# A change to a kernel

A Trainium2 kernel in raw Bass. Each change is traced through the code before it is run; then its result is given, and at the end why.

## The inputs

From the reference program:

~~~python
D_MODEL = 1024
BATCH = 1
SEQ = 256
DEPTH = 2
GRID_W = 64
CTX_LEN = 256
EPS = 1e-6
MIX_WIDTH = D_MODEL
FOURIER_WIDTH = MIX_WIDTH // 4
N_FOURIER_HEADS = 4
FOURIER_HEAD_DIM = FOURIER_WIDTH // N_FOURIER_HEADS
POOL_WIDTH = MIX_WIDTH // 4
POOL_WINDOWS = (2, 4, 8, 16)
POOL_GROUP_DIM = POOL_WIDTH // len(POOL_WINDOWS)
ATTN_WIDTH = MIX_WIDTH // 2
HEAD_DIM = 128
N_Q_HEADS = ATTN_WIDTH // HEAD_DIM
N_KV_HEADS = 2
Q_PER_KV = N_Q_HEADS // N_KV_HEADS
KV_WIDTH = N_KV_HEADS * HEAD_DIM
ROPE_HALF = HEAD_DIM // 2
ROPE_THETA = 10000.0
Q_BLOCK = 128
F_OFF = 0
P_OFF = F_OFF + FOURIER_WIDTH
Q_OFF = P_OFF + POOL_WIDTH
K_OFF = Q_OFF + ATTN_WIDTH
V_OFF = K_OFF + KV_WIDTH
IN_WIDTH = V_OFF + KV_WIDTH
N_EXPERTS = 16
EC_CAPACITY_FACTOR = 2
EXPERT_FF = D_MODEL
CHUNK = 64
D_RWKV = D_MODEL // 2
RWKV_HEAD = 64
RWKV_HEADS = D_RWKV // RWKV_HEAD
LORA_W = 64
LORA_A = 64
LORA_V = 32
LORA_G = 160
RWKV_GN_EPS = 64e-5
D_MLSTM = D_MODEL // 2
MLSTM_HEADS = 4
CONV_W = 4
def setup_inputs(seed=0):
    out = dict(first_inputs(seed))
    for name, value in second_inputs(seed + 1).items():
        if name != "x":
            out[name + "_2"] = value
    return out
def setup_inputs(seed=0):
    import zlib
    import numpy as np
    out = dict(_drawn_inputs(seed))
    spreads = {}
    factors = {'norm1_g': 6.621,
     'norm2_g': 4.078,
     'q_norm_g': 8.0,
     'k_norm_g': 8.0,
     'rw_w_up_2': 3.898,
     'rw_a0_2': 3.094,
     'rw_k_k_2': 197.382,
     'rw_gn_w_2': 58.832,
     'rw_gn_b_2': 129.879,
     'vres_bias_2': 200.0,
     'ml_conv_b_2': 8.0,
     'ml_i_bias_2': 200.0,
     'ml_norm_w_2': 52.93,
     'ffn1_norm_2': 8.0,
     'rw_k_a_2': 3.926,
     'rw_r_k_2': 4.021,
     'vres_down_2': 8.0,
     'vres_up_2': 8.0,
     'ffn2_norm_2': 8.0}
    for name, (base, spread) in spreads.items():
        noise = np.random.default_rng([zlib.crc32(name.encode()), seed]).standard_normal(out[name].shape)
        drawn = base * np.exp(spread * noise) if base else spread * noise
        out[name] = __import__('jax').numpy.asarray(drawn.astype(out[name].dtype))
    for name, factor in factors.items():
        out[name] = (out[name] * factor).astype(out[name].dtype)
    return out
~~~

## The kernel

This version passes the check below. Parts that the changes do not touch are left out, as marked.

~~~python
from contextlib import ExitStack
import numpy as np
import concourse.bass as bass
from concourse import mybir
F32 = mybir.dt.float32
ALU = mybir.AluOpType
ACT = mybir.ActivationFunctionType
AX = mybir.AxisListType
P = 128
D = 1024
KC = D // P
SEQ = 256
TT = SEQ // P
DEPTH = 2
NE = 16
# ... lines 16 to 18 left out
HD = 128
NQ = 4
# ... lines 21 to 27 stand in the diff
TILE = KC * 512
D_FF = 2816
FC = D_FF // P
CH = 64
ZC = 48
# ... lines 33 to 36 left out
    def at(self, n):
        return self.base + n
class Steps:
# ... lines 40 to 44 left out
    def settle(self):
        if self.order.count > 0:
            self.eng.wait_ge(self.order.h, self.order.count)
# ... lines 48 to 50 left out
class Core:
    def __init__(self, nc, ctx):
        self.nc = nc
        self.signals = []
        def sig(name):
# ... lines 56 to 62 stand in the diff
        self.pe = sig("matmuls_ready")
        self.pe2 = sig("down_products_ready")
# ... lines 65 to 79 left out
        self.first = sig("conditioning_landed")
# ... lines 81 to 103 left out
        self.headed = sig("head_products")
        self.opened = sig("output_gate_ready")
# ... lines 106 to 116 left out
        self.chosen = sig("chosen_tokens_ready")
        self.shared = sig("token_shares_ready")
        self.gathered = sig("tokens_gathered")
        self.staged = sig("expert_inputs_ready")
        self.given = sig("shares_turned_and_read")
        self.scattered = sig("expert_outputs_scattered")
# ... lines 123 to 128 stand in the diff
        for s in self.signals:
            s.base = s.count
    def mark(self, ins, s):
        ins.then_inc(s.h, 1)
        s.count += 1
    def load(self, eng, loads, signal=None):
        signal = self.loaded if signal is None else signal
        for place, src in loads:
            eng.dma_start(place, src).then_inc(signal.h, 16)
            signal.count += 16
    def all_loaded(self, eng):
        eng.wait_ge(self.loaded.h, self.loaded.count)
    def place_tiles(self, allowed, opened, shut):
        free, self.home, self.turn, self.due = list(range(SLOTS)) + opened[0], [], [], {}
# ... lines 143 to 149 stand in the diff
                here = [s for s in free if s in allowed(n)]
                if not here:
                    break
                free.remove(here[0])
                loads[here[0]] += 1
                self.home.append(here[0])
                self.turn.append(loads[here[0]])
                self.due.setdefault(used, []).append(n)
    def slot(self, n):
# ... lines 159 to 165 stand in the diff
    def refill(self, sp, n0, count):
        for n in range(n0, n0 + count):
            if n + 1 in self.due:
                sp.wait_ge(self.used.h, n + 1)
                self.follow(sp, n)
    def arrived(self, pe, n):
        pe.wait_ge(self.landed[self.home[n]].h, 16 * self.turn[n])
# ... lines 173 to 179 left out
class Norm:
    def __init__(self, K, X, H, sq, gain, source, eps=EPS):
        self.K, self.X, self.H, self.sq, self.gain, self.source, self.eps = K, X, H, sq, gain, source, eps
        self.sum, self.var, self.r = K.tmp[:, 0:SEQ], K.tmp[:, SEQ:2 * SEQ], K.tmp[:, 2 * SEQ:3 * SEQ]
    def refresh(self, v, c):
        K, x = self.K, self.X[:, c, :]
# ... lines 186 to 191 left out
        K = self.K
# ... lines 193 to 208 left out
        K = self.K
# ... lines 210 to 213 left out
        K, sq = self.K, self.sq
# ... lines 215 to 220 left out
        K = self.K
# ... lines 222 to 224 left out
        K = self.K
# ... lines 226 to 228 left out
    def scalar_root(self, a_):
        K = self.K
        a_.wait_ge(K.turned.h, K.turned.at(1))
# ... lines 232 to 256 stand in the diff
    a_.wait_ge(K.dve.h, K.dve.at(2))
    K.mark(a_.activation(K.tmp[:, 512:512 + n], K.tmp[:, 512:512 + n], ACT.Sqrt), K.act)
def unit_tensor(K, pe, n, bank):
# ... lines 260 to 272 left out
def ada_product(K, pe, sil, n, bank):
    w = K.slot(n).rearrange("p (k f) -> p k f", k=KC)
    for k in range(KC):
        q = 32 * (k % 4)
        m = pe.matmul(K.PS[q:q + 32, bank, :], sil[:, k, :], w[:, k, :], start=k < 4, stop=k >= 4,
                      skip_group_check=True, tile_position=(0, q))
# ... lines 279 to 286 left out
def opening_stage(K, sil, cT, R, H, rows, bias, ada, gain, ga, first):
    nc, n0, N = K.nc, K.eaten, 4
    one = 1 if first else 0
    with nc.Block() as block:
        @block.sync
        def _(sp):
            K.refill(sp, n0, N)
        @block.scalar
        def _(a_):
            if first:
                a_.wait_ge(K.first.h, K.first.count)
                a_.wait_ge(K.dve2.h, K.dve2.at(1))
                K.mark(a_.activation(sil[:, :, 0:2], cT, ACT.Silu), K.act2)
                a_.wait_ge(K.tokens.h, K.tokens.count)
            unit_scalar_head(K, a_, R, H)
            for t in range(N):
                if t == 2:
                    unit_scalar_root(K, a_, 512)
                a_.wait_ge(K.used.h, n0 + t + 1)
                K.mark(a_.activation(rows[:, t * 512:(t + 1) * 512], K.PS[:, t % 2, :], ACT.Copy), K.act2)
# ... lines 307 to 323 left out
        def _(v):
            st = Steps(v, K.dve_order)
            if first:
                K.mark(v.memset(sil, 0.0), K.dve2)
                v.wait_ge(K.tokens.h, K.tokens.count)
            unit_vector(K, v, st, R, H, 512, 7)
            v.wait_ge(K.pe.h, K.pe.at(2))
            st(v.tensor_tensor(ada[:, 0:16, :], columns_of(K, 2, 0, 32), bc(bias[:, 0:16], 2, 2), ALU.add))
            st(v.tensor_scalar(ga, ada[:, 8:16, :], 1.0, None, ALU.add))
            st(v.tensor_tensor(ga, ga, bc(gain, 2, 2), ALU.mult))
    K.eaten += N
    K.end()
def heads_project_stage(K, H, n, ga, shift, sil, groups, loads, zero):
    nc, n0, tiles = K.nc, K.eaten, len(groups)
    jobs = [job for group in groups for job in group]
    with nc.Block() as block:
        @block.sync
        def _(sp):
            K.refill(sp, n0, tiles)
# ... lines 343 to 347 left out
        def made(eng, c):
            t, last, count = place_of[c]
            if last:
                eng.wait_ge(K.used.h, n0 + t + 1)
            else:
                eng.wait_ge(K.pe.h, K.pe.at(count))
# ... lines 354 to 389 left out
        def _(a_):
            for k in range(KC):
                K.mark(a_.activation(H[:, k, SEQ:2 * SEQ], H[:, k, SEQ:2 * SEQ], ACT.Identity, scale=ga[:, k, 1:2],
                                     bias=shift[:, k, 1:2]), K.odd)
            a_.wait_ge(K.dve2.h, K.dve2.at(1))
            K.load(a_, loads)
# ... lines 396 to 414 left out
def head_norm_rope_stage(K, x, sizes, gains, sq, turned, stat):
# ... lines 416 to 419 left out
    with K.nc.Block() as block:
        @block.scalar
        def _(a_):
            for h in range(half, heads):
                K.mark(a_.activation(sq[:, h, 0:sizes[h]], x[:, h, 0:sizes[h]], ACT.Square), K.act2)
            a_.wait_ge(K.dve.h, K.dve.at(2 * half + heads - half + 1))
            K.mark(a_.activation(stat[:, 0:nc_], stat[:, 32:32 + nc_], ACT.Sqrt), K.act)
        @block.tensor
        def _(pe):
            for i, (h, t) in enumerate(cols):
# ... lines 430 to 434 left out
                m = pe.matmul(K.PS[:, 0, i:i + 1], sq[:, h, t * P:(t + 1) * P], K.ones[:, 0:1], start=i == 0, stop=i == nc_ - 1,
                              skip_group_check=True)
# ... lines 437 to 473 left out
def attention_stage(K, q, k, v_, jobs, prob, probT, stat, mix, sil=None, rows=None, NA=0, sums=()):
    nc, n0 = K.nc, K.eaten
# ... lines 476 to 483 left out
    with nc.Block() as block:
# ... lines 485 to 522 left out
        def _(sp):
            K.refill(sp, n0, NA)
# ... lines 525 to 529 left out
        def _(v):
# ... lines 531 to 537 left out
            for i in range(n):
# ... lines 539 to 542 left out
                if i < NA:
                    v.wait_ge(K.used.h, n0 + i + 1)
# ... lines 545 to 622 left out
        def _(v):
            st = Steps(v, K.dve_order)
            v.wait_ge(K.pe.h, K.pe.at(1))
            K.mark(v.tensor_copy(G, K.PS[:, 0:2, :]), K.dve)
            v.wait_ge(K.pe.h, K.pe.at(2))
            K.mark(v.tensor_copy(Dp, K.PS[:, 2:4, 0:SEQ]), K.dve)
            v.wait_ge(K.pe.h, K.pe.at(3))
            K.mark(v.tensor_copy(Y, K.PS[:, 4:6, 0:SEQ]), K.dve)
            v.wait_ge(K.pe.h, K.pe.at(4))
            for c in range(2):
                st.go(v.tensor_scalar(mix[:, 2 + c, t0:t0 + SEQ], K.PS[:, 6, c * 256:(c + 1) * 256],
                                      W["pool_scale"][:, c:c + 1], None, ALU.mult))
            v.wait_ge(K.pe.h, K.pe.at(5))
            st(v.tensor_copy(mix[:, 0:2, t0:t0 + SEQ], K.PS[:, 7, :].rearrange("p (c t) -> p c t", c=2)))
    K.end()
def gather(pe, M, S, g, piece, bank):
    s, half = piece // 2, piece % 2
    for c in range(4):
        for t in range(TT):
            m = pe.matmul(bank[:, c * P:(c + 1) * P], M.Htm[:, s * TT + t, (4 * half + c) * P:(4 * half + c + 1) * P],
                          M.selr[g % 2][:, (t * S + s) * P:(t * S + s + 1) * P], start=c + t == 0, stop=c == 3 and t == TT - 1,
                          skip_group_check=True)
# ... lines 645 to 650 left out
def choose(K, st, v, M, S, g, codes):
    n, pick, chosen = S * TT, M.Pg[g % 2], M.selr[g % 2]
# ... lines 653 to 657 left out
    v.wait_ge(K.chosen.h, K.chosen.count)
# ... lines 659 to 662 left out
def mix_route_stage(K, mix, R, streams, ada, norm2, bias, sil, rows, wr, wr2, M):
    nc, n0, S = K.nc, K.eaten, streams
    n, nt = S * SEQ, S * TT
    shift, scale, gate2 = ada[:, 24:32, :], ada[:, 32:40, :], ada[:, 40:48, :]
    ga = K.ga2
# ... lines 668 to 672 left out
    work, place, code = (K.tmp[0:S * NE, 256 * j:256 * j + 256] for j in (1, 2, 3))
# ... lines 674 to 678 left out
    with nc.Block() as block:
        @block.sync
        def _(sp):
            K.refill(sp, n0, 4)
        @block.tensor
        def _(pe):
# ... lines 685 to 697 left out
            for c in range(KC):
# ... lines 699 to 707 left out
                if c == 0:
                    for k in range(KC):
                        m = pe.matmul(PR[0:2, 400:400 + NE], shift[:, k, :], wr[:, k, :], start=k == 0, stop=k == KC - 1,
                                      skip_group_check=True)
# ... lines 712 to 724 left out
            for i in range(TT):
                m = pe.matmul(PR[0:S * NE, i * P:(i + 1) * P], aff[:, i * S * NE:(i + 1) * S * NE], K.ident, start=i == 0, stop=i == TT - 1,
                              skip_group_check=True)
# ... lines 728 to 736 left out
            pe.wait_ge(K.chosen.h, K.chosen.at(1))
# ... lines 738 to 740 left out
        def _(a_):
# ... lines 742 to 760 left out
            for t in range(2):
                a_.wait_ge(K.used.h, n0 + 2 + t + 1)
# ... lines 763 to 769 left out
        def _(v):
# ... lines 771 to 777 left out
            for c in range(KC):
                if c % 4 < 3:
                    v.wait_ge(K.pe.h, K.pe.at(3 * (c // 4) + c % 4 + 1))
                else:
                    v.wait_ge(K.used.h, n0 + c // 4 + 1)
# ... lines 783 to 793 left out
            v.wait_ge(K.first.h, K.first.at(1))
# ... lines 795 to 801 left out
            v.wait_ge(K.first.h, K.first.at(2))
# ... lines 803 to 822 left out
            for piece in range(1, 2 * S, 2):
                v.wait_ge(K.pe2.h, K.pe2.at(piece + 1))
                for out, src, c, s in expert_columns(M, 0, piece, K.PS[:, piece, :]):
                    st.go(v.tensor_scalar(out, src, ga[:, c, s:s + 1], shift[:, c, s:s + 1], ALU.mult, ALU.add))
            st.settle()
# ... lines 828 to 834 stand in the diff
    def first(e):
        return n0 + (4 + 6 * (e - 1) if e else 0)
    def down(e):
        return n0 + 6 * NE - 2 if e == NE - 1 else first(e + 1) + 4
# ... lines 839 to 850 left out
        return [(g, p, 6 + p % 2) for p in range(a, b)]
# ... lines 852 to 858 stand in the diff
                n = first(e) + 2 * hf
                K.arrived(pe, n)
                K.arrived(pe, n + 1)
                w = [K.slot(n + j).rearrange("p (k f) -> p k f", k=KC) for j in range(2)]
# ... lines 863 to 877 left out
            def down_up(e):
# ... lines 879 to 882 left out
                if e >= 1:
# ... lines 884 to 889 stand in the diff
                        if k == KC - 1:
                            K.mark(m, K.used)
            added = 0
            for e in range(NE + 1):
# ... lines 894 to 905 left out
                for g, piece, i in gathers(e):
                    if g >= 2:
                        pe.wait_ge(K.chosen.h, K.chosen.at(g - 1))
# ... lines 909 to 911 left out
                for g, bank in turns(e):
                    if g >= 2:
                        pe.wait_ge(K.shared.h, K.shared.at(g - 1))
# ... lines 915 to 938 left out
        def _(a_):
# ... lines 940 to 943 left out
            def act_hidden(e):
                for hf in range(2):
                    a_.wait_ge(K.used.h, first(e) + 2 * hf + 2)
                    K.mark(a_.activation(hs[64:64 + S * CAP, hf, :], K.PS[0:S * CAP, hf, :], ACT.Silu), K.act)
            def act_out(e):
                a_.wait_ge(K.used.h, down(e) + 2)
# ... lines 950 to 965 left out
        def _(v):
# ... lines 967 to 971 left out
            def vector_out(e):
                v.wait_ge(K.used.h, down(e) + 2)
# ... lines 974 to 977 left out
            for e in range(NE + 1):
# ... lines 979 to 995 left out
                if e in (2, 6):
                    g = e // 4 + 2
                    if g == 3:
                        v.wait_ge(K.gathered.h, K.gathered.at(2 * S))
# ... lines 1000 to 1005 stand in the diff
    at, out = 0, {}
    for name, width in items:
        out[name] = (at, width)
        at += width
    return out, at
CONST1, N_CONST1 = columns([("ident", P), ("ones", P), ("rotT", P), ("pick", 2), ("dft_d", 256), ("cos", SEQ), ("sin", SEQ),
                            ("iota", CAP)])
# ... lines 1013 to 1019 stand in the diff
    ada, ga1, ga2 = K.small[:, 0:96].rearrange("p (j s) -> p j s", s=2), \
        K.small[:, 96:112].rearrange("p (j s) -> p j s", s=2), K.small[:, 112:128].rearrange("p (j s) -> p j s", s=2)
    sil = K.sil.rearrange("p (k s) -> p k s", k=KC)
    K.ga2 = ga2
    for layer in range(layers):
        last = layer == DEPTH - 1
        n_out = SEQ if last else 2 * SEQ
        streams = n_out // SEQ
        vec = K.vec[:, layer * N_VEC1:(layer + 1) * N_VEC1]
# ... lines 1029 to 1037 left out
        scr = A[:, 10240:12288]
        W = {"dft_n": A[:, 12288:13312].rearrange("p (i s t) -> p i s t", i=2, s=2),
# ... lines 1040 to 1043 left out
        loads = [(W["dft_n"], T["dft_n"]), (W["pool_m"], T["pool_m"]),
# ... lines 1045 to 1071 left out
        M = Arrays()
        M.Htm, M.hs, M.hT = A[:, 0:4096].rearrange("p (i f) -> p i f", i=4), A[:, 4096:5120].rearrange("p (h f) -> p h f", h=2), \
            A[:, 5120:5632].rearrange("p (k s) -> p k s", k=KC)
        M.Pg, M.selr, M.GT = (A[:, 5632:6144], A[:, 11264:11776]), (A[:, 11776:12288], A[:, 16384:16896]), (A[:, 10240:10752], A[:, 10752:11264])
        M.XS = [A[:, 12288 + 2048 * b:14336 + 2048 * b].rearrange("p (k e s) -> p k e s", k=KC, e=4) for b in range(2)]
        M.Y = [K.H[:, 2048 * b:2048 * b + 2048].rearrange("p (s f) -> p s f", s=2) for b in range(2)]
# ... lines 1078 to 1084 stand in the diff
NH = 8
NM = 4
NCH = SEQ // CH
# ... lines 1088 to 1094 stand in the diff
    up = scr[:, 2048:2560].rearrange("p (c t) -> p c t", c=2)
    BODY = 3
    LOOPS = (STEPS - 2) // BODY
    MEAN = 6
    with nc.Block() as block:
# ... lines 1100 to 1123 left out
        def add(pe, j, b, n, wait, first=False, last=False):
            wait(n)
            w = K.slot(n).rearrange("p (c f) -> p c f", c=4)[:, 0:2, :]
            for c in range(2):
                pe.wait_ge(K.dve.h, K.dve.at(0) + 2 * j + c + 1)
                for o in range(KC):
                    m = pe.matmul(K.PS[:, o // 2, (o % 2) * SEQ:(o % 2 + 1) * SEQ], w[:, c, o * P:(o + 1) * P], hid[:, b, c, :],
                                  start=first and c == 0 and o % 2 == 0, stop=last and c == 1 and o % 2 == 1,
                                  skip_group_check=True)
            m.then_inc(K.pe2.h, 1)
        @block.tensor
        def _(pe):
# ... lines 1136 to 1140 left out
            with pe.Fori(0, LOOPS) as i:
                def looped(n):
                    pe.wait_ge(K.landed[K.home[n]].h, 16 * i + 16 * K.turn[n])
# ... lines 1144 to 1149 left out
            pe.sem_inc(K.used.h, 2 * STEPS)
        @block.sync
        def _(sp):
            def hidden_used(j):
# ... lines 1154 to 1159 stand in the diff
            K.follow(sp, n0 + 1)
            add_used(0)
            K.follow(sp, n0 + 2)
            win, wout = K.ffn_src
            with sp.Fori(0, LOOPS - 1) as i:
                for b in range(BODY):
                    hidden_used(BODY * i + b + 2)
                    sp.dma_start(K.slot(n0 + 3 + 2 * b), win[bass.ds(BODY * i + b + 5, 1), :, :]
                                 .rearrange("o p f -> p (o f)")).then_inc(K.landed[K.home[n0 + 3 + 2 * b]].h, 16)
                    add_used(BODY * i + b + 1)
                    sp.dma_start(K.slot(n0 + 4 + 2 * b)[:, 0:2 * D], wout[bass.ds(BODY * i + b + 4, 1), :, :]
                                 .rearrange("o p f -> p (o f)")).then_inc(K.landed[K.home[n0 + 4 + 2 * b]].h, 16)
# ... lines 1172 to 1185 left out
        def _(a_):
            if not headed:
                N.scalar_head(a_)
            N.scalar_root(a_)
            silu(a_, 0)
            silu(a_, 1)
# ... lines 1192 to 1197 stand in the diff
                v.tensor_tensor(sg[:, c, :], K.PS[:, 4 + c, 0:SEQ], N.r, ALU.mult).then_inc(K.linear.h, 1)
                v.tensor_tensor(up[:, c, :], K.PS[:, 4 + c, SEQ:2 * SEQ], N.r, ALU.mult).then_inc(K.dve2.h, 1)
# ... lines 1200 to 1203 left out
        def _(v):
            st = Steps(v, K.dve_order)
            if not headed:
                N.vector_head(v)
            N.vector_sum(v, st, here=not headed)
            N.vector_turn(v, st, MEAN)
            N.ready(v)
            gate(v, 0, 0)
            gate(v, 1, 1)
            with v.Fori(0, LOOPS) as i:
                for b in range(BODY):
                    gate(v, BODY * i + b + 2, (b + 2) % 3)
# ... lines 1216 to 1226 left out
MIX_ORDER = [4 * t + j for t in MIX_TILES for j in range(4)][:-1]
def mixer_stage(K, N, Z, QK, loads, A, vc, causal, VF, layer):
    nc, n0, H = K.nc, K.eaten, N.H
    last = len(MIX_ORDER) - 1
    FIRST = (4, 5, 6, 7)
    MEAN = 0
    spare = (K.tmp[:, 3 * SEQ:4 * SEQ], K.sil, Z[:, ZC - 1, :])
    moved = [12, 13, 14] + list(range(12))
    rest, mu = K.small[:, 208:223], vc("mu")
    taps, w, bias = Z[:, 15:23, :], vc("conv_w"), vc("conv_b")
    rows = slice(32, 32 + NM)
    one, f, n, lf, F_, g, _, em = (A.rows[rows, k * SEQ:(k + 1) * SEQ] for k in range(8))
    M = A.M[rows, :]
# ... lines 1240 to 1242 left out
    def bank(p):
        return FIRST[p] if p < 4 else (1, 2, 3, 0)[p % 4]
    def made(eng, p):
        if p % 4 == 3 or p == last:
            eng.wait_ge(K.used.h, n0 + p // 4 + 1)
        else:
            eng.wait_ge(K.pe.h, K.pe.at(3 * (p // 4) + p % 4 + 1))
    with nc.Block() as block:
        @block.sync
        def _(sp):
            K.load(sp, loads)
            K.refill(sp, n0, len(MIX_TILES))
# ... lines 1255 to 1435 left out
        def _(v):
# ... lines 1437 to 1452 left out
            def decays(h):
                v.wait_ge(K.scored.h, K.scored.at(h + 1))
                if h >= 2:
                    v.wait_ge(K.headed.h, K.headed.at(h - 1))
# ... lines 1457 to 1463 left out
            def keep(h):
                v.wait_ge(K.headed.h, K.headed.at(h + 1))
# ... lines 1466 to 1480 left out
            for p, chunk in enumerate(MIX_ORDER):
# ... lines 1482 to 1555 left out
                if p == 31:
                    v.wait_ge(K.hturned.h, K.hturned.at(1))
                    v.wait_ge(K.opened.h, K.opened.at(1))
# ... lines 1559 to 1594 left out
                        st.go(v.tensor_tensor_scan(C[:, c, :], K.const("keep", CONST2), LD[:, c, :], 0.0, ALU.mult, ALU.add))
# ... lines 1596 to 1609 left out
            v.wait_ge(K.read.h, K.read.at(last + 1))
    K.eaten += len(MIX_TILES)
    K.end()
def out_stage(K, mix, N):
    nc, n0, R = K.nc, K.eaten, N.X
    with nc.Block() as block:
        @block.sync
        def _(sp):
            K.refill(sp, n0, 2)
        @block.tensor
        def _(pe):
            for t in range(2):
                K.arrived(pe, n0 + t)
                w = K.slot(n0 + t).rearrange("p (k f) -> p k f", k=KC)
                for j in range(4):
                    for k in range(KC):
                        m = pe.matmul(K.PS[:, 4 * t + j, 0:SEQ], w[:, k, j * P:(j + 1) * P], mix[:, k, :],
                                      start=k == 0, stop=k == KC - 1)
                    K.mark(m, K.pe if j < 3 else K.used)
        @block.vector
        def _(v):
            for c in range(KC):
                if c % 4 < 3:
                    v.wait_ge(K.pe.h, K.pe.at(3 * (c // 4) + c % 4 + 1))
                else:
                    v.wait_ge(K.used.h, n0 + c // 4 + 1)
                K.mark(v.tensor_tensor(R[:, c, :], K.PS[:, c, 0:SEQ], R[:, c, :], ALU.add), K.fresh)
                N.gained(v, c)
            v.wait_ge(K.scaled.h, K.scaled.at(KC))
        @block.scalar
        def _(a_):
            N.scalar_head(a_)
            a_.wait_ge(K.squared.h, K.squared.at(KC))
    K.eaten += 2
    K.end()
def final_stage(K, N, out):
    PIECES = 2
    per = KC // PIECES
    with K.nc.Block() as block:
        @block.vector
        def _(v):
            st = Steps(v, K.dve_order)
            N.vector_head(v)
            N.vector_turn(v, st, 4)
            v.wait_ge(K.scaled.h, K.scaled.at(KC))
            N.ready(v)
            for i in range(PIECES):
                h = N.H[:, i * per:(i + 1) * per, :]
                K.mark(v.tensor_tensor(h, h, bc(N.r, 1, per), ALU.mult), K.dve)
        @block.scalar
        def _(a_):
            N.scalar_head(a_)
            N.scalar_root(a_)
        @block.tensor
        def _(pe):
            for c in range(KC):
                pe.wait_ge(K.squared.h, K.squared.at(c + 1))
                m = pe.matmul(K.PS[:, 4, 0:SEQ], K.ones, N.sq[:, c, :], start=c == 0, stop=c == KC - 1)
            K.mark(m, K.mean)
        @block.sync
        def _(sp):
            for i in range(PIECES):
                sp.wait_ge(K.dve.h, K.dve.at(i + 1))
                sp.dma_start(out[:, i * per:(i + 1) * per, :], N.H[:, i * per:(i + 1) * per, :]).then_inc(K.stored.h, 16)
            sp.wait_ge(K.stored.h, 16 * PIECES)
    K.end()
def unit(c, h):
    return (h % 2) * NH + (c // 2) * 4 + h // 2
def units(fn):
    last = None
    for c in range(NCH):
        for h in range(NH):
# ... lines 1682 to 1687 stand in the diff
        def _(pe):
            for n, (a, b) in enumerate(((Bt, Q), (Kt, Q), (Kt, R), (Bt, R))):
                m = units(lambda c, i, o, h, f, p: pe.matmul(
                    K.PS[o, 2 * n + h % 2, (unit(c, h) % NH) * CH:(unit(c, h) % NH + 1) * CH], a[f, p, c * CH:(c + 1) * CH],
                    b[f, p, c * CH:(c + 1) * CH], start=unit(c, h) % NH == 0, stop=c >= 2 and p == 3, skip_group_check=True))
                K.mark(m, K.pe)
            for n, a in enumerate((V, Kt, Bt, Q)):
                pe.wait_ge(K.dve.h, K.dve.at(n + 1))
                for i in range(TT):
                    for c in range(4):
                        m = pe.transpose(K.PS[:, 2 * n + i, c * P:(c + 1) * P], a[:, c, i * P:(i + 1) * P], K.ident)
                K.mark(m, K.pe)
        @block.vector
        def _(v):
            for n, (out, mask) in enumerate(((LT, K.strict), (MT, K.strict), (RK, K.incl), (RB, K.incl))):
                v.wait_ge(K.pe.h, K.pe.at(n + 1))
                K.mark(v.tensor_tensor(out, K.PS[:, 2 * n:2 * n + 2, :].rearrange("p i (h t) -> p (i h) t", h=NH),
                                       bc(mask, 1, TT * NH), ALU.mult), K.dve)
            v.wait_ge(K.dve.h, K.dve.at(4))
        @block.scalar
        def _(a_):
            for n, out in enumerate((Vt, Ktt, Btt, Qtt)):
                a_.wait_ge(K.pe.h, K.pe.at(5 + n))
                K.mark(a_.activation(out, K.PS[:, 2 * n:2 * n + 2, :], ACT.Copy), K.act)
            a_.wait_ge(K.act.h, K.act.at(4))
    K.end()
def rwkv_inverse_stage(K, LT, X, XT, Pr, off, levels, eye, MT, Vt, Qtt, MV, U, XQ):
# ... lines 1715 to 1718 left out
    with K.nc.Block() as block:
# ... lines 1720 to 1752 left out
        def _(a_):
            for b in range(1, LEVELS):
                for g in range(2):
                    a_.wait_ge(K.pe.h, K.pe.at(4 * b - 1 + g))
                    K.mark(a_.activation(of(Pr, g), K.PS[:, g, :].rearrange(flat, h=NH), ACT.Copy), K.act)
                if b == 1:
                    a_.wait_ge(K.pe2.h, K.pe2.at(1))
                    K.mark(a_.activation(MV, K.PS[:, 6:8, :], ACT.Copy), K.act2)
            a_.wait_ge(K.act.h, K.act.at(2 * LEVELS - 2))
# ... lines 1762 to 1778 stand in the diff
                for g in range(2):
                    pe.wait_ge(K.dve.h, K.dve.at(2 * b + g))
                    K.mark(product(0, off, X, g), K.pe)
                for g in range(2):
                    pe.wait_ge(K.act.h, K.act.at(2 * b - 1 + g))
                    if b < LEVELS - 1:
# ... lines 1785 to 1795 stand in the diff
def recurrence_stage(K, XQ, R, RK, RB, Vt, Ktt, Btt, U, SA, S, Y, wend, sq, gn_w, gn_b, BON, G, YA, YB, H, r, gates, late, out):
    nc, n0 = K.nc, K.eaten
    GATES, BRANCH = n0 + 1, n0 + 2
    LATE_BANKS, A_BANKS = (0, 1, 6, 7), (0, 1, 2, 5)
    ga, gb = gates[:, 0:KC, :], gates[:, KC:2 * KC, :]
# ... lines 1801 to 1803 left out
    def split(a):
        return a.rearrange("p (a b v) -> p b a v", b=2, v=CH)
    with nc.Block() as block:
        @block.sync
        def _(sp):
            K.refill(sp, n0, 3)
        @block.tensor
        def _(pe):
# ... lines 1812 to 1820 left out
            def gate(j):
# ... lines 1822 to 1875 left out
        def _(a_):
            for b in range(2):
                K.mark(a_.activation(gb[:, 4 * b:4 * b + 4, :], gb[:, 4 * b:4 * b + 4, :], ACT.Sigmoid), K.opened)
            for c in early:
                K.mark(a_.activation(ga[:, c, :], ga[:, c, :], ACT.Sigmoid), K.opened)
            s = K.small[:, 128 + 16:128 + 32]
            a_.wait_ge(K.normed.h, K.normed.at(1))
            K.mark(a_.activation(s, s, ACT.Sqrt), K.vrooted)
            for j, c in enumerate(late):
                a_.wait_ge(K.lateread.h, K.lateread.at(j + 1))
                K.mark(a_.activation(ga[:, c, :], ga[:, c, :], ACT.Sigmoid), K.opened)
            a_.wait_ge(K.opened.h, K.opened.at(2 + KC))
        @block.vector
        def _(v):
            st = Steps(v, K.dve_order)
            def weigh_b(j):
                if j < KC - 1:
                    v.wait_ge(K.beside.h, K.beside.at(j + 1))
                else:
                    v.wait_ge(K.used.h, n0 + 1)
                v.wait_ge(K.opened.h, K.opened.at(1 + j // 4))
                K.mark(v.tensor_tensor(gb[:, j, :], K.PS[:, 6 + j % 2, 0:SEQ], gb[:, j, :], ALU.mult), K.besideread)
            def read_gate(j):
                if j < 3:
                    v.wait_ge(K.late.h, K.late.at(j + 1))
                else:
                    v.wait_ge(K.used.h, GATES + 1)
                K.mark(v.tensor_tensor(ga[:, late[j], :], K.PS[:, LATE_BANKS[j], 0:SEQ], r, ALU.mult), K.lateread)
            for c in range(NCH):
# ... lines 1905 to 1933 left out
                v.wait_ge(K.dve.h, K.dve.at(3 * c + 3 if c < NCH - 1 else 3 * c + 2))
# ... lines 1935 to 1961 left out
            v.wait_ge(K.opened.h, K.opened.at(2 + KC))
            v.wait_ge(K.besideread.h, K.besideread.at(KC))
            for j in range(KC):
                if j < KC - 1:
                    v.wait_ge(K.headed.h, K.headed.at(j + 1))
                else:
                    v.wait_ge(K.used.h, BRANCH + 1)
# ... lines 1969 to 1974 left out
def block2(K, T, layers=DEPTH):
    nc, m = K.nc, K.main
    chunks = "p (c t) -> p c t"
    X = m[:, 4096:6144].rearrange(chunks, c=KC)
    H = m[:, 0:2048].rearrange(chunks, c=KC)
    Z = m[:, 6144:6144 + ZC * SEQ].rearrange(chunks, c=ZC)
    F0 = 6144 + ZC * SEQ
# ... lines 1982 to 1990 left out
    vec = K.vec
    def vc(name):
        at, w = VEC2[name]
        return vec[:, at:at + w]
    K.strict, K.incl, K.heads64 = K.const("strict", CONST2), K.const("incl", CONST2), K.const("heads64", CONST2)
    K.ident, K.ones = K.const("ident", CONST2), K.const("ones", CONST2)
    causal = K.const("causal", CONST2).rearrange("p (i t) -> p i t", i=TT)
    H2 = m[:, 2048:4096].rearrange(chunks, c=KC)
    sq = Z[:, 40:48, :]
# ... lines 2000 to 2007 stand in the diff
        mixed = norm("mix", "products")
# ... lines 2009 to 2011 left out
        a.wa, a.gu, a.gu2, a.G = aux[:, 0:512], aux[:, 512:1024], aux[:, 1024:1536], c4(aux[:, 1536:2560])
        a.vd, a.vu = aux[:, 2560:2816].rearrange("p (k f) -> p k f", k=KC), aux[:, 2816:3328]
        a.low, a.M = aux[:, 3328:3584], aux[:, 3584:3840]
# ... lines 2015 to 2021 left out
        a.vg, a.sq = c4(array(F0 + 2064)), z3
        a.gcol = K.small[:, 152:160].rearrange("p (i h) -> p i h", h=NM)
        a.ecol = K.small[:, 160:168].rearrange("p (i h) -> p i h", h=NM)
        a.mean = K.small[:, 128:136].rearrange("p (i h) -> p i h", h=NM)
# ... lines 2026 to 2032 stand in the diff
        mixer_stage(K, mixed, Z, QK, loads, a, vc, causal, VF, layer)
        def mat(a):
            return a.rearrange("p (u t) -> p u t", u=TT * NH)
# ... lines 2036 to 2040 left out
        rwkv_inverse_stage(K, mat(z3), mat(f0), mat(d1), mat(z1), mat(z2), K.const("levelsT", CONST2).rearrange("p (b t) -> p b t", b=6),
                           K.const("eye2", CONST2), mat(z4), tok(e0), tok(s3), tok(z4), tok(z1), c4(z2))
        S = Z[:, 12, :].rearrange("p (a v) -> p a v", a=4)
        recurrence_stage(K, c4(z2), c4(z0), mat(z5), mat(f2), tok(e0), tok(e1), tok(s2), tok(z1), tok(z4), S, tok(d0), wend, z3,
                         vc("gn_w"), vc("gn_b"), c4(f1), a.G, c4(z0), Z[:, 15:19, :], H, mixed.r, Z[:, 31:47, :],
# ... lines 2046 to 2055 stand in the diff
    L = DEPTH
    w, mu = I["w_in_2"], I["shift_mu_2"]
# ... lines 2058 to 2064 left out
    first = [(0, 1536), (1536, 1664), (1664, 1792), (1792, 1824)]
# ... lines 2066 to 2079 left out
        T[n] = c(I[n + "_2"])
    T["br_a"], T["br_b"] = col_tiles(I["br_a_2"], D)[:, 0], col_tiles(I["br_b_2"], D)[:, 0]
    T["mix_out"] = col_tiles(I["w_out_2"])
def build_tiles(K, T, layers1=DEPTH, layers2=DEPTH):
    for layer in range(layers1):
        w_in, ada = ([(TILE, T[name][layer, t]) for t in range(n)] for name, n in (("w_in", 3), ("ada_w", 12)))
        K.tiles += ada[0:4] + w_in[0:2] + ada[4:6] + w_in[2:3] + ada[6:10]
        K.tiles += [(TILE, T["w_out"][layer, t]) for t in range(2)] + ada[10:12]
        gu = [[(TILE, w[layer, e, h]) for h in range(2) for w in (T["gate"], T["up"])] for e in range(NE)]
        dn = [[(TILE, T["down"][layer, e, h]) for h in range(2)] for e in range(NE)]
        K.tiles += gu[0]
# ... lines 2091 to 2096 stand in the diff
            for j in range(1, FC // 2):
                t += [(TILE, win[layer, j]), (2 * D, wout[layer, j - 1])]
# ... lines 2099 to 2108 left out
def program(nc, *args, layers1=DEPTH, layers2=DEPTH):
    T = dict(zip(INS, args[:-1]))
    out = args[-1]
    with ExitStack() as ctx:
        K = Core(nc, ctx)
        def sb(name, width):
            return ctx.enter_context(nc.sbuf_tensor(name, [P, width], F32))
        ring = sb("weight_ring", SLOTS * TILE)
        main = sb("main", 4096 + 4096 + WORK)
        K.R = main[:, 0:4096]
        K.H = main[:, 4096:8192]
        K.work = main[:, 8192:8192 + WORK]
        K.HW = main[:, 4096:4096 + 8192]
        K.main = main[:, :]
        shared = sb("constants", N_CONST2 + 3840)
        consts, spare = shared[:, 0:N_CONST2], N_CONST2 + 3840 - TILE
        assert N_CONST1 <= spare
        K.vec = sb("vectors", max(DEPTH * N_VEC1, N_VEC2))[:, :]
        K.small = sb("small", 384)[:, :]
# ... lines 2128 to 2134 stand in the diff
            return consts[:, at:at + w]
        K.ident, K.ones, K.rotT, K.pick, K.dft_d = (const(n) for n in ("ident", "ones", "rotT", "pick", "dft_d"))
        K.cos, K.sin, K.iota = const("cos"), const("sin"), const("iota")
        K.const = const
        build_tiles(K, T, layers1, layers2)
# ... lines 2140 to 2147 stand in the diff
            @block.sync
            def _(sp):
                K.load(sp, [(K.tmp[:, 0:16], T["cT"]), (consts[:, 0:N_CONST1], T["consts1"]),
                            (K.vec[:, 0:DEPTH * N_VEC1].rearrange("p (l c) -> p l c", l=DEPTH), T["vec1"].rearrange("l p c -> p l c"))], K.first)
                R = K.R.rearrange("p (k t) -> p k t", k=KC)
# ... lines 2153 to 2163 stand in the diff
    rot = np.zeros((P, P))
    for half in (0, 64):
# ... lines 2166 to 2193 left out
    c["keep"] = np.tile(t % CH != 0, (P, 1))
    consts = [np.concatenate([c[name].astype(np.float32) for name in table], 1) for table in (CONST1, CONST2)]
# ... lines 2196 to 2204 left out
def host_layout(np, I):
# ... lines 2206 to 2208 left out
    def col_tiles(w, width=512):
# ... lines 2210 to 2214 left out
        L, k, _ = w.shape
# ... lines 2216 to 2220 left out
    T = {}
# ... lines 2222 to 2229 left out
        T[name] = col_tiles(I[name])
    T["gate"], T["up"], T["down"] = col_tiles(I["w_gate"]), col_tiles(I["w_up"]), col_tiles(I["w_down"])
# ... lines 2232 to 2248 left out
~~~

## The check

Each version is built for the chip and then run in the instruction-level simulator with its race detector on. The run must end, and the outputs must be finite and agree with the reference within bounds. A version can fail by a data race, a semaphore race, a deadlock, NaN or inf, wrong values, a read of memory that it has not written, or a refusal by the build. The simulator fills memory that was never written with NaN and refuses most reads of bytes that still belong to an earlier tile.

## Change 1, to the kernel above

~~~diff
--- before.py
+++ after.py
@@ -21,7 +21,7 @@
 NKV = 2
 IN_W = 1536
 SLOTS = 6
-SPARE, MIXED = 6, 7
+SPARE, MIXED, ONCE = 6, 7, 8
 ROUTED = 17
 TILES1 = ROUTED + 6 * NE
 MIX = 6144
@@ -56,7 +56,7 @@
             s = Signal(nc, ctx, name)
             self.signals.append(s)
             return s
-        self.landed = [sig(f"weights_landed_{k}") for k in range(SLOTS + 2)]
+        self.landed = [sig(f"weights_landed_{k}") for k in range(SLOTS + 3)]
         self.used = sig("weights_used")
         self.loaded = sig("small_loads_landed")
         self.stored = sig("output_stored")
@@ -123,6 +123,8 @@
         self.added = sig("residual_updated")
         self.late = sig("late_gate_products")
         self.lateread = sig("late_gates_read")
+        self.rest = sig("second_half_landed")
+        self.split = set()
         self.tiles = []
         self.eaten = 0
     def end(self):
@@ -143,7 +145,7 @@
         loads = [0] * len(self.places)
         for used in range(len(self.tiles) + 1):
             if used > 0:
-                free += [self.home[used - 1]] + opened.get(used, [])
+                free += [s for s in self.home[used - 1:used] if s != ONCE] + opened.get(used, [])
                 free = [s for s in free if s not in shut.get(used, [])]
             while len(self.home) < len(self.tiles):
                 n = len(self.home)
@@ -159,7 +161,11 @@
         return self.places[self.home[n]]
     def issue(self, sp, n):
         width, s = self.tiles[n]
-        sp.dma_start(self.slot(n)[:, 0:width], s).then_inc(self.landed[self.home[n]].h, 16)
+        first = width // 2 if n in self.split else width
+        sp.dma_start(self.slot(n)[:, 0:first], s[:, 0:first]).then_inc(self.landed[self.home[n]].h, 16)
+        if first < width:
+            sp.dma_start(self.slot(n)[:, first:width], s[:, first:width]).then_inc(self.rest.h, 16)
+            self.rest.count += 16
     def follow(self, sp, n):
         for m in self.due.get(n + 1, ()):
             self.issue(sp, m)
@@ -232,25 +238,6 @@
         K.mark(a_.activation(self.r, self.r, ACT.Sqrt), K.rooted)
     def ready(self, eng):
         eng.wait_ge(self.K.rooted.h, self.K.rooted.at(1))
-def load_stage(K, loads):
-    with K.nc.Block() as block:
-        @block.scalar
-        def _(a_):
-            K.load(a_, loads)
-            K.all_loaded(a_)
-    K.end()
-def prefetch_stage(K, loads, zero=None):
-    with K.nc.Block() as block:
-        if zero is not None:
-            @block.vector
-            def _(v):
-                K.mark(v.memset(zero, 0.0), K.dve)
-        @block.scalar
-        def _(a_):
-            if zero is not None:
-                a_.wait_ge(K.dve.h, K.dve.at(1))
-            K.load(a_, loads)
-    K.end()
 def unit_scalar_head(K, a_, src, dst):
     K.mark(a_.activation(dst[:, KC // 2:, :], src[:, KC // 2:, :], ACT.Square), K.act)
 def unit_scalar_root(K, a_, n):
@@ -828,7 +815,7 @@
             v.wait_ge(K.shared.h, K.shared.at(2))
     K.eaten += 4
     K.end()
-def moe_stage(K, M, R, ga, shift, gate, streams):
+def moe_stage(K, M, R, ga, shift, gate, streams, layer, loads):
     n0, S = K.eaten, streams
     hs, hT = M.hs, M.hT
     TURNED, GIVEN = 2, 6
@@ -852,7 +839,11 @@
     with K.nc.Block() as block:
         @block.sync
         def _(sp):
-            K.refill(sp, n0, 6 * NE)
+            K.refill(sp, n0, 6 * NE // 2)
+            if loads:
+                sp.wait_ge(K.chosen.h, K.chosen.at(2))
+                K.load(sp, loads)
+            K.refill(sp, n0 + 6 * NE // 2, 6 * NE // 2)
         @block.tensor
         def _(pe):
             def gate_up(e, hf):
@@ -884,6 +875,8 @@
                     pe.wait_ge(K.dve2.h, K.dve2.at(S * e))
                 w = [K.slot(n + j).rearrange("p (k f) -> p k f", k=KC) for j in range(2)]
                 for k in range(KC):
+                    if k == KC // 2 and n + 1 in K.split:
+                        pe.wait_ge(K.rest.h, 16 * (layer + 1))
                     for j in range(2):
                         m = pe.matmul(K.PS[64 * j:64 * j + S * CAP, 3 + j, :], hT[:, k, 0:S * CAP], w[j][:, k, :],
                                       start=k == 0, stop=k == KC - 1, tile_position=(0, 64 * j))
@@ -1000,6 +993,8 @@
                     choose(K, st, v, M, S, g, M.codes[:, 0:S * TT * NE])
                     share(K, v, M, S, g)
             v.wait_ge(K.added.h, K.added.at(2 * done))
+            if loads:
+                K.all_loaded(v)
     K.eaten += 6 * NE
     K.end()
 def columns(items):
@@ -1013,7 +1008,7 @@
 CONST2, N_CONST2 = columns([("ident", P), ("ones", P), ("heads64", P), ("strict", CH), ("incl", CH), ("levelsT", 6 * CH),
                             ("eye2", CH), ("causal", TT * SEQ), ("keep", SEQ)])
 VEC1, N_VEC1 = columns([("ada_b", 48), ("norm1", KC), ("norm2", KC), ("qg", 1), ("kg", 1), ("pool_scale", 2)])
-def block1(K, T, layers=DEPTH, parts=99):
+def block1(K, T, second_block, layers=DEPTH):
     nc, A = K.nc, K.work
     R = K.R.rearrange("p (k t) -> p k t", k=KC)
     H = K.H.rearrange("p (k t) -> p k t", k=KC)
@@ -1078,7 +1073,7 @@
         M.aff, M.codes, M.r = K.small[:, 256:320], K.small[:, 320:384], K.tmp[:, 36:40]
         mix_route_stage(K, mix, R, streams, ada, vc("norm2"), vc("ada_b"), sil, A[:, 10752:11776].rearrange("p (i f) -> p i f", i=2), wr,
                         scr[:, 0:256].rearrange("p (s k e) -> p s k e", s=2, k=KC), M)
-        moe_stage(K, M, R, ga2, ada[:, 24:32, :], ada[:, 40:48, :], streams)
+        moe_stage(K, M, R, ga2, ada[:, 24:32, :], ada[:, 40:48, :], streams, layer, second_block if last else [])
 VEC2, N_VEC2 = columns([("ffn1", KC), ("mix", KC), ("mu", 15), ("w0", 4), ("a0", 4), ("k_k", 4), ("k_a", 4), ("r_k", 4), ("gn_w", 4),
                         ("gn_b", 4), ("vres_b", 4), ("conv_w", 32), ("conv_b", 8), ("ml_norm", 4), ("ffn2", KC), ("gates_b", 1),
                         ("final", KC)])
@@ -1088,7 +1083,7 @@
 GN_EPS = 64e-5
 ML_EPS = 1e-5
 EXP_M_HALF = float(np.exp(-0.5))
-def ffn_stage(K, N, scr, headed):
+def ffn_stage(K, N, scr, headed, loads=()):
     nc, n0, STEPS, H = K.nc, K.eaten, FC // 2, N.H
     hid = scr[:, 0:3 * 512].rearrange("p (b c t) -> p b c t", b=3, c=2)
     sg = scr[:, 1536:2048].rearrange("p (c t) -> p c t", c=2)
@@ -1154,6 +1149,7 @@
                 sp.wait_ge(K.pe.h, 2 * j + K.pe.at(2))
             def add_used(j):
                 sp.wait_ge(K.pe2.h, 1 * j + K.pe2.at(1))
+            K.load(sp, loads)
             hidden_used(0)
             K.follow(sp, n0)
             hidden_used(1)
@@ -1192,6 +1188,8 @@
             with a_.Fori(0, LOOPS) as i:
                 for b in range(BODY):
                     silu(a_, BODY * i + b + 2)
+            if loads:
+                K.all_loaded(a_)
         def gate(v, j, b):
             for c in range(2):
                 v.wait_ge(K.pe.h, 2 * j + K.pe.at(c + 1))
@@ -1682,6 +1680,14 @@
             o, f = (c % 2) * CH, (h % 2) * CH
             last = fn(c, c // 2, slice(o, o + CH), h, slice(f, f + CH), h // 2)
     return last
+def paired_units(fn):
+    last = None
+    for i in range(TT):
+        for h in range(NH):
+            for c in (2 * i, 2 * i + 1):
+                o, f = (c % 2) * CH, (h % 2) * CH
+                last = fn(c, i, slice(o, o + CH), h, slice(f, f + CH), h // 2)
+    return last
 def rwkv_matrices_stage(K, Q, R, Kt, Bt, V, LT, MT, RK, RB, Vt, Ktt, Btt, Qtt):
     with K.nc.Block() as block:
         @block.tensor
@@ -1762,17 +1768,17 @@
         @block.tensor
         def _(pe):
             def product(bank, a, b, g):
-                for c in range(NCH):
-                    o = slice((c % 2) * CH, (c % 2) * CH + CH)
+                for i in range(TT):
                     for p in range(4):
-                        u = unit(c, 2 * p + g)
-                        m = pe.matmul(K.PS[o, bank + g, (u % NH) * CH:(u % NH + 1) * CH], a[o, u, :], b[o, u, :],
-                                      start=u % NH == 0, stop=c >= 2 and p == 3, skip_group_check=True)
+                        for c in (2 * i, 2 * i + 1):
+                            o, u = slice((c % 2) * CH, (c % 2) * CH + CH), unit(c, 2 * p + g)
+                            m = pe.matmul(K.PS[o, bank + g, (u % NH) * CH:(u % NH + 1) * CH], a[o, u, :], b[o, u, :],
+                                          start=u % NH == 0, stop=c >= 2 and p == 3, skip_group_check=True)
                 return m
             pe.wait_ge(K.dve.h, K.dve.at(1))
             for g in range(2):
                 K.mark(product(0, off, X, g), K.pe)
-            K.mark(units(lambda c, i, o, h, f, p: pe.matmul(
+            K.mark(paired_units(lambda c, i, o, h, f, p: pe.matmul(
                 K.PS[o, 6 + i, h * CH:(h + 1) * CH], MT[o, unit(c, h), :], Vt[o, i, h * CH:(h + 1) * CH],
                 start=h == 0, stop=h == NH - 1, skip_group_check=True)), K.pe2)
             for b in range(1, LEVELS):
@@ -1785,11 +1791,11 @@
                         product(2, XT, Pr, g)
                     K.mark(product(4, Pr, XT, g), K.pe)
             pe.wait_ge(K.dve.h, K.dve.at(2 * LEVELS + 1))
-            K.mark(units(lambda c, i, o, h, f, p: pe.matmul(
+            K.mark(paired_units(lambda c, i, o, h, f, p: pe.matmul(
                 K.PS[f, 2 + c % 2, (2 * p + i) * CH:(2 * p + i + 1) * CH], Qtt[o, i, h * CH:(h + 1) * CH],
                 XT[o, unit(c, h), :], start=i + p == 0, stop=c >= 2 and p == 3, skip_group_check=True)), K.pe)
             pe.wait_ge(K.act2.h, K.act2.at(1))
-            K.mark(units(lambda c, i, o, h, f, p: pe.matmul(
+            K.mark(paired_units(lambda c, i, o, h, f, p: pe.matmul(
                 K.PS[o, i, h * CH:(h + 1) * CH], XT[o, unit(c, h), :], MV[o, i, h * CH:(h + 1) * CH],
                 start=h == 0, stop=h == NH - 1, skip_group_check=True)), K.pe)
     K.end()
@@ -2000,8 +2006,6 @@
     def norm(name, source, h=H):
         return Norm(K, X, h, sq, vc(name), source)
     for layer in range(layers):
-        if layer > 0:
-            load_stage(K, [])
         K.ffn_src = (T["f1_in"][layer], T["f1_out"][layer])
         start = K.R.rearrange("p (k t) -> p k t", k=KC)[:, :, 0:SEQ]
         ffn_stage(K, norm("ffn1", "products" if layer > 0 else start), m[:, F0:F0 + 2560], False)
@@ -2026,7 +2030,8 @@
         a.var = K.small[:, 136:144]
         a.den = K.small[:, 144:152].rearrange("p (i h) -> p i h", h=NM)
         wend = a.wend = K.small[:, 176:192].rearrange("p (a c) -> p a c", a=4)
-        loads = [(a.wa[0:64, :], T["rw_w_up"][layer]), (a.wa[64:128, :], T["rw_a_up"][layer]), (a.gu, T["rw_g_up"][layer, 0:P, :]),
+        loads = [(K.const("keep", CONST2), T["consts2"][:, CONST2["keep"][0]:])] if layer == 0 else []
+        loads += [(a.wa[0:64, :], T["rw_w_up"][layer]), (a.wa[64:128, :], T["rw_a_up"][layer]), (a.gu, T["rw_g_up"][layer, 0:P, :]),
                  (a.gu2[0:32, :], T["rw_g_up"][layer, P:P + 32, :])]
         if layer > 0:
             loads += [(a.vd, T["vres_down"][layer - 1].rearrange("(k p) f -> p k f", p=P)), (a.vu[0:32, :], T["vres_up"][layer - 1])]
@@ -2046,10 +2051,8 @@
                          [4 * MIX_LATE + j - 31 for j in range(4)], H)
         second = norm("ffn2", None, H2)
         out_stage(K, H, second)
-        if layer + 1 < layers:
-            prefetch_stage(K, [(vec[:, 0:N_VEC2], T["vec2"][layer + 1])])
         K.ffn_src = (T["f2_in"][layer], T["f2_out"][layer])
-        ffn_stage(K, second, m[:, F0:F0 + 2560], True)
+        ffn_stage(K, second, m[:, F0:F0 + 2560], True, [(vec[:, 0:N_VEC2], T["vec2"][layer + 1])] if layer + 1 < layers else [])
     final_stage(K, norm("final", "products"), K.out)
 def host_layout2(np, I, T, fm, col_tiles, ffn_tiles, row_tiles):
     c = np.ascontiguousarray
@@ -2091,6 +2094,7 @@
         for e in range(1, NE):
             K.tiles += gu[e] + dn[e - 1]
         K.tiles += dn[NE - 1]
+        K.split.add(len(K.tiles) - 1)
     for layer in range(layers2):
         def ffn(win, wout):
             t = [(TILE, win[layer, 0])]
@@ -2128,7 +2132,7 @@
         K.tmp = sb("tmp", 1024)[:, :]
         K.sil = sb("conditioning", 256)[:, :]
         K.aux = shared[:, N_CONST2:N_CONST2 + 3840]
-        K.places = [ring[:, TILE * s:TILE * (s + 1)] for s in range(SLOTS)] + [shared[:, spare:spare + TILE], K.work[:, MIX:MIX + TILE]]
+        K.places = [ring[:, TILE * s:TILE * (s + 1)] for s in range(SLOTS)] + [shared[:, spare:spare + TILE], K.work[:, MIX:MIX + TILE], K.H]
         K.PS = ctx.enter_context(nc.psum_tensor("banks", [P, 8, 512], F32))[:, :, :]
         def const(name, table=CONST1):
             at, w = table[name]
@@ -2140,8 +2144,8 @@
         block = layers1 * TILES1
         def allowed(n):
             more = [SPARE] if n < block else []
-            return list(range(SLOTS)) + more + ([MIXED] if n < block and n % TILES1 >= ROUTED else [])
-        K.place_tiles(allowed, {0: [SPARE], **{TILES1 * layer + ROUTED - 2: [MIXED] for layer in range(layers1)}},
+            return list(range(SLOTS)) + more + ([MIXED, ONCE] if n < block and n % TILES1 >= ROUTED else [])
+        K.place_tiles(allowed, {0: [SPARE], **{TILES1 * layer + ROUTED - 2: [MIXED, ONCE] for layer in range(layers1)}},
                       {TILES1 * (layer + 1): [MIXED] for layer in range(layers1)})
         K.out = out
         with nc.Block() as block:
@@ -2153,11 +2157,9 @@
                 K.load(sp, [(R[:, :, 0:SEQ], T["xT"]), (R[:, :, SEQ:], T["ctxT"])], K.tokens)
                 K.follow(sp, -1)
         K.end()
-        if layers1:
-            block1(K, T, layers1)
-        if layers2:
-            load_stage(K, [(consts[:, 0:N_CONST2], T["consts2"]), (K.vec[:, 0:N_VEC2], T["vec2"][0])])
-            block2(K, T, layers2)
+        keep, _ = CONST2["keep"]
+        block1(K, T, [(consts[:, 2 * P:keep], T["consts2"][:, 2 * P:keep]), (K.vec[:, 0:N_VEC2], T["vec2"][0])], layers1)
+        block2(K, T, layers2)
 def host_constants(np):
     f = np.float64
     c = {"ident": np.eye(P), "ones": np.ones((P, P)), "heads64": np.kron(np.eye(2), np.ones((64, 64)))}
~~~

### Trace

1. Hunks in order.
   - Constant `ONCE = 8`; `landed` grows to 9 signals; new `rest` semaphore and `split` set.
   - `place_tiles` never returns ONCE to `free`; `issue` splits a tile in `split` into two DMAs.
   - `load_stage` and `prefetch_stage` are removed.
   - `moe_stage` gains `layer, loads`; sync refills in two halves around a load; PE waits on `rest`; vector waits on `loaded`.
   - `ffn_stage` gains `loads` on sync and a wait on scalar.
   - `paired_units` and `product` reorder matmuls in PSUM banks 0 to 7.
   - "keep" moves to the mixer's loads; `K.split.add` is added; `K.places[8] = K.H`; `allowed` and `opened` include ONCE; `program` passes the second block's constants.

2. Placement. Per layer, tiles are ada 4, w_in 2, ada 2, w_in 1, ada 4 (13), w_out 2 (15), ada 2 (17 = ROUTED), then 96 expert tiles. TILES1 = 113. Seven slots circulate before used = 15, so tiles 0 to 20 are placed by used = 14. At used = 15, `free` is [home[14], MIXED, ONCE], and tiles 21, 22, 23 take them in that order. Tile 23 goes to ONCE. In layer 1, used = 128 gives 134, 135, 136, and 136 - 113 = 23 again. `loads` is sized by `len(self.places)` = 9, matching the nine `landed` signals.

3. Does tile 23 in `K.H` collide with `M.Y`, which fills `K.H[:, 0:4096]`? Tile 23 belongs to expert 1, hf = 1 (first(1) = n0 + 4 = 21, pair 23/24). down(0) = first(1) + 4 = 25, and `act_out(0)` and `vector_out(0)` wait for used >= 27. Matmuls complete in program order, as the Trainium skill's tensor engine page states, so tile 23 is consumed by then. ONCE is not reused within the layer. The printed output path cannot touch the tile early.

4. Does anything else still read `K.H` when tile 23 is issued, in `mix_route_stage` after used reaches 15? The stage takes mix, R, rows, wr and M, not H. Printed operands include `M.Htm` at A[0:4096], `mix`, `K.tmp` and XS at A[12288:]. The place for its squares is in left-out lines. No printed line puts one in `K.H`; this stays an unseen point.

5. Does the extra slot break the FFN loop's fixed slots? Tiles n >= 226 use only the six ring slots. Once 226 tiles are used, every ring slot holds a second-block tile, and each release feeds n + 6 into the slot of n. The loop body handles 2 × 3 = 6 tiles, so `home[n0+3+2b]` recurs. `turn` counts the loads per slot up to and including the tile's own, and the loop adds 16 per trip. It holds.

6. Split tile. `len(K.tiles) - 1` is 112, then 225. In `down_up(15)`, n = n0 + 94 = 111, so n + 1 = 112 is in the set. Half the width is 2048 = 4 × 512, exactly k = 0..3; PE waits on `rest` before k = 4 for 16, then 32. The base count is zero and only these DMAs increment it; layer 1's cannot be in flight during layer 0's wait. The `used` mark is still on k = 7, so reuse follows both halves.

7. The sync wait. Could `K.chosen.at(2)` block weights that it needs? First refill ends at used = n0 + 48. first(8) = n0 + 46, so PE is in expert 8 while several later tiles have already been issued. The vector's group-3 `choose` runs at e = 6, needing `gathered.at(2*S)` and outputs of earlier experts. None needs a tile beyond those already issued, so there is no cycle.

8. What does the load overwrite? consts[:, 256:1472] and vec. CONST2: three 128s (384), strict and incl (512), levelsT 384 (896), eye2 (960), causal 512 (1472). "keep" starts at 1472; SPARE starts at 1728 + 3840 - 4096 = 1472, adjacent to the load's consts[:, 256:1472] and disjoint from it. Old CONST1 entries there include iota, needed by `choose`; `choose` contains `v.wait_ge(K.chosen.h, K.chosen.count)`, and at(2) follows group 3, the last group. ident and ones at 0:256 have the same names and positions in both tables. moe's arguments `ga2`, shift and gate live in `K.small`, not vec.

9. Waits removed with the stages. `all_loaded(v)` ends the moe stage; sync is traced earlier, so its total includes these loads. The final moe block precedes block2. For layer 1's vec, the old prefetch had no wait before ffn2, so ffn2 already ran beside that write. The scalar `all_loaded(a_)` after its loop, outside any loop count, replaces `load_stage(K, [])`.

10. "keep" in layer 0's mixer: SPARE tiles are all consumed before block2, so the write is safe. The printed reader is `tensor_tensor_scan` on LD. The `loaded` wait that covers it is in left-out lines; the low-rank weights come in the same list on the same signal, and a total wait covers keep too.

11. Reordered matmuls. `product`: u % 8 = 4i + p; start falls at i = p = 0, once for each partition half (c = 0, 1), still first in its bank and half. The Trainium skill's PSUM page makes the cleared region bank × quadrant, so c = 1's start leaves c = 0's bits intact. For Qtt, banks 2 + c % 2 and halves f: starts at h = 0 and 1, i = 0, each first in its bank and half. MT and MV: h = 0 is first per bank i and half. Within each reordered group, different row tiles write either different banks or different quadrants, so the measured collision condition is not met there. The last matmul is still c = 3, h = 7, or p = 3 in `product`, so marks still cover all.

12. Weighing. No printed line yields a cycle, stale read or wrong flag. The riskiest new access is the weight tile in `K.H`: against `M.Y` it is closed by the `down(e) + 2` waits, and against the routing stage only by the absence of H among its printed operands. The forecast is a pass, with that hidden point as the main residue.

Verdict before the run: it passes the check (chance of passing: 77 in 100).

### Result

The version passed the check. It also gave the right result on a Trainium2 chip.

## Why change 1 passed

A near version failed with a data race:

~~~text
RaceCondition: Single-core race (core 0)
READ(main) without proper synchronization with prior op WRITE(main) that updates small_loads_landed to 272, but this READ only waited on small_loads_landed >= 256. The prior op is SDMA packets on HWDGE queue of SP (qSPDynamicHW) engines 0,1,2,3,4,5,6,7,8,9,10,11,12,13,14,15 (#192 on engine 0).
Prior Instruction I-5041 :  SP DMACopy wait:S[chosen_tokens_ready]>=8 out=[dt.float32@main_set+20480:[[25088, 128], [1, 1024]]] in=[dt.float32@in_dft_n_set:[[1024, 128], [1, 1024]]] queue=qSPDynamicHW mode=Copy oob_is_err=True cce_op=AluOpType.bypass single_packet=False ant_dge_precooked=True  update:S[small_loads_landed]+=16
[cut]
~~~

From that version to this one:

~~~diff
--- before.py
+++ after.py
@@ -1009,5 +1009,5 @@
                             ("eye2", CH), ("causal", TT * SEQ), ("keep", SEQ)])
 VEC1, N_VEC1 = columns([("ada_b", 48), ("norm1", KC), ("norm2", KC), ("qg", 1), ("kg", 1), ("pool_scale", 2)])
-def block1(K, T, loads, layers=DEPTH):
+def block1(K, T, second_block, layers=DEPTH):
     nc, A = K.nc, K.work
     R = K.R.rearrange("p (k t) -> p k t", k=KC)
@@ -1074,5 +1074,5 @@
         mix_route_stage(K, mix, R, streams, ada, vc("norm2"), vc("ada_b"), sil, A[:, 10752:11776].rearrange("p (i f) -> p i f", i=2), wr,
                         scr[:, 0:256].rearrange("p (s k e) -> p s k e", s=2, k=KC), M)
-        moe_stage(K, M, R, ga2, ada[:, 24:32, :], ada[:, 40:48, :], streams, layer, loads if last else [])
+        moe_stage(K, M, R, ga2, ada[:, 24:32, :], ada[:, 40:48, :], streams, layer, second_block if last else [])
 VEC2, N_VEC2 = columns([("ffn1", KC), ("mix", KC), ("mu", 15), ("w0", 4), ("a0", 4), ("k_k", 4), ("k_a", 4), ("r_k", 4), ("gn_w", 4),
                         ("gn_b", 4), ("vres_b", 4), ("conv_w", 32), ("conv_b", 8), ("ml_norm", 4), ("ffn2", KC), ("gates_b", 1),
~~~

`second_block` names the constants and the vector that the last `moe_stage` must fetch. Inside its layer loop `block1` also assigns a local, `loads = [(W["dft_n"], T["dft_n"]), ...`. That assignment stands before the `moe_stage` call, so a parameter also named `loads` would be rebound by Python and the wrong list handed on.

The near version did that: `def block1(K, T, loads, ...)` and `loads if last else []`. Its message shows it. The SP copy after `chosen_tokens_ready` >= 8 has `in_dft_n_set` as source and writes `main` at 20480, 1024 columns wide. `K.work` begins at 8192 in `main`, and 8192 + 12288 = 20480, the start of `W["dft_n"]`. The same bytes begin `M.XS[0]`, A[:, 12288:14336], which the experts still use. The reading instruction is cut; it is likely a read of `M.XS[0]`. It had waited only for `small_loads_landed` >= 256, while the copy raises it to 272.

In the passing version the `second_block` entry for the constants targets consts[:, 256:1472] and the other targets `K.vec`, neither in `main`, and `K.all_loaded(v)` closes the stage. The rule is Python's rebinding, read from the code; the race comes from the message. The near version's later stages without their constants are not run.

The trace in hindsight. The forecast was right, but the near version's cause was not met. Step 8 decided it for the load: it took the targets as consts[:, 256:1472] and vec, recounted here as right. It did not ask whether `second_block` reaches `moe_stage` under a name that the loop leaves alone, though `loads = [(W["dft_n"], ...` is printed.

Steps 4 and 10 rest on left-out lines: the users of `K.H` in the routing stage, and the wait before "keep" is read. The passing run settles both for the simulator, and the right result was also obtained on a chip.

To carry over. When a change passes a new list of loads through a function's parameter, look for a local of the same name assigned before the use, and check that the destination bytes are those of the intended list.
